# A change to a kernel

A Trainium2 kernel in raw Bass for eight cores. Each change is traced through the code before it is run; then its result is given, and at the end why.

## The inputs

From the reference program:

~~~python
D_MODEL = 1024
BATCH = 1
SEQ = 4096
DEPTH = 1
GRID_W = 64
CTX_LEN = 256
D_MIX = D_MODEL
D_A = D_MIX // 2
D_B = D_MIX - D_A
CHUNK = 128
SGU_GROUPS = 4
SGU_CH = D_A // SGU_GROUPS
NA_HEAD_DIM = 64
NA_HEADS = D_B // NA_HEAD_DIM
WIN_R = 8
WIN_C = 16
D_IN = 3 * D_A + 4 * D_B
BRANCH_WIDTHS = (D_A, D_A, D_A, D_B, D_B, D_B, D_B)
SPLIT_POINTS = tuple(int(s) for s in np.cumsum(BRANCH_WIDTHS)[:-1])
KV_START = 3 * D_A + D_B
KV_END = 3 * D_A + 3 * D_B
EPS = 1e-6
NEG_INF = -1e30
kernel_name = "hybrid_sgu_natten_prefix_block"
_drawn_inputs = setup_inputs
def setup_inputs(seed: int = 0) -> dict:
    key = jax.random.key(seed)
    ks = jax.random.split(key, 16)
    f32 = jnp.float32
    nrm = lambda k, shape: jax.random.normal(k, shape, dtype=f32)
    return {
        "x": nrm(ks[0], (BATCH, SEQ, D_MODEL)),
        "c": nrm(ks[1], (BATCH, D_MODEL)),
        "ctx": nrm(ks[2], (BATCH, CTX_LEN, D_MODEL)),
        "c_ctx": nrm(ks[3], (D_MODEL,)),
        "w_ada": nrm(ks[4], (DEPTH, D_MODEL, 3 * D_MODEL)) * (0.5 * D_MODEL ** -0.5),
        "b_ada": nrm(ks[5], (DEPTH, 3 * D_MODEL)) * 0.02,
        "norm_g": 1.0 + 0.02 * nrm(ks[6], (DEPTH, D_MODEL)),
        "w_in": nrm(ks[7], (DEPTH, D_MODEL, D_IN)) * D_MODEL ** -0.5,
        "sgu_norm_g": 1.0 + 0.02 * nrm(ks[8], (DEPTH, D_A)),
        "w_spatial": nrm(ks[9], (DEPTH, SGU_GROUPS, CHUNK, CHUNK)) * CHUNK ** -0.5,
        "b_spatial": nrm(ks[10], (DEPTH, SGU_GROUPS, CHUNK)) * 0.02,
        "q_norm_g": 1.0 + 0.02 * nrm(ks[11], (DEPTH, NA_HEAD_DIM)),
        "k_norm_g": 1.0 + 0.02 * nrm(ks[12], (DEPTH, NA_HEAD_DIM)),
        "rpb": nrm(ks[13], (DEPTH, NA_HEADS, 2 * WIN_R - 1, 2 * WIN_C - 1)) * 0.02,
        "w_out": nrm(ks[14], (DEPTH, D_MIX, D_MODEL)) * D_MIX ** -0.5,
    }
def setup_inputs(seed=0):
    import zlib
    import numpy as np
    out = dict(_drawn_inputs(seed))
    spreads = {}
    factors = {'ctx': 5.773,
     'b_ada': 6.379,
     'norm_g': 8.0,
     'sgu_norm_g': 8.0,
     'b_spatial': 8.0,
     'q_norm_g': 8.0,
     'k_norm_g': 8.0,
     'rpb': 8.0}
    for name, (base, spread) in spreads.items():
        noise = np.random.default_rng([zlib.crc32(name.encode()), seed]).standard_normal(out[name].shape)
        drawn = base * np.exp(spread * noise) if base else spread * noise
        out[name] = __import__('jax').numpy.asarray(drawn.astype(out[name].dtype))
    for name, factor in factors.items():
        out[name] = (out[name] * factor).astype(out[name].dtype)
    return out
~~~

## The kernel

This version passes the check below. Parts that the changes do not touch are left out, as marked.

~~~python
from contextlib import ExitStack
import numpy as np
import concourse.bass as bass
from concourse import mybir
F32 = mybir.dt.float32
F32R = mybir.dt.float32r
ACT = mybir.ActivationFunctionType
ALU = mybir.AluOpType
AX = mybir.AxisListType
CORES = 8
P = 128
D = 1024
KT = D // P
SEQ, CTX = 4096, 256
DA = 512
GROUPS = 4
H, DH = 8, 64
GW = 64
ROWS = SEQ // GW // CORES
OWN = ROWS * GW
OT = OWN // P
WR, WC = 8, 16
RPR, RPC = 2 * WR - 1, 2 * WC - 1
SLOTS = 2 * ROWS
LT = SLOTS * GW // P
TILES = LT + CTX // P
GR, HC = 4, 32
NG = OWN // P
KR, KC = GR + WR - 1, HC + WC // 2
LAT = KR * KC
KEYS = LAT + CTX
CR = 3
CHUNKS = [(r * KC, min(CR, KR - r) * KC) for r in range(0, KR, CR)] + [(LAT, P), (LAT + P, P)]
LC = len(CHUNKS) - 2
TR = KR + GR - 1
TPAD = HC - WC // 2
TW = RPC + 2 * TPAD + 1
ITEMS = NG * H
EPS = 1e-6
MASKED = 1e30
HIGHEST = 3.0e38
FIRST = OT
# ... lines 43 to 49 stand in the diff
SRING = 4
PARTS = ((0, 0), (0, 1), (1, 0))
V_STORES = 4
NKV, NIN, NW = 2 * KT, 7 * KT, 9 * KT
C_NORM, C_SHIFT, C_SCALE, C_GATE, C_COND, C_GQ, C_GK, NCOL = (*(i * KT for i in range(5)), 6 * KT, 6 * KT + 1, 6 * KT + 2)
SLOT_OF = [GR + 2 * i for i in range(OT)] + [0, 2, GR + ROWS, GR + ROWS + 2]
B_MOD, QUADS = 4, 4
B_SUMS, B_FIRST = (0, 1, 2, 3), 5
B_RSTD = 4
B_TURN = (1, 2, 3)
FIRST_K, FIRST_V = (7, 5, 0, 1), (6, 2, 3)
COL_BANKS, TOK_BANKS = (0, 1, 2, 3), (4, 5, 6, 7)
B_SCORE = (2, 0)
# ... lines 63 to 68 stand in the diff
def k_bank(t):
    return FIRST_K[t] if t < FIRST else (7 if t % 2 else 5)
# ... lines 71 to 74 left out
    return late.index((t, job)) if (t, job) in late else t - 1 if job == "k" else None
def turn_bank(t):
    return B_TURN[(t + 1) % 3]
def build_program(nc):
# ... lines 79 to 85 left out
    wmod_d = inp("w_mod", [KT, P, 2 * D])
# ... lines 87 to 95 left out
    table_d = nc.dram_tensor("bias_tables", [NG, HC, H * TR, KC], F32, kind="Internal").ap()
    es = ExitStack()
    def sb(name, shape, dt=F32, stack=es):
        return stack.enter_context(nc.sbuf_tensor(name, shape, dt))
    def overlay(name, *stages):
        made, most = [], 0
        for stage in stages:
            with ExitStack() as here:
                made.append([sb(n, s, dt, here) for n, s, dt in stage])
            most = max(most, sum(int(np.prod(s[1:])) for _, s, _ in stage))
        sb(name, [P, most])
        return made
    def sem(name):
        return es.enter_context(nc.semaphore(name))
# ... lines 110 to 113 left out
    cond_tanh, pick = sb("cond_tanh", [P, 2 * KT]), sb("pick", [P, 2])
    gq = sb("gq_scaled", [P, 1])
    a_col, b_col = (sb(n, [P, 2, KT]) for n in ("a_col", "b_col"))
    minus_half, ones = sb("minus_half", [P, 16]), sb("ones", [P, 2])
# ... lines 118 to 121 left out
    bias, mask = [sb(f"bias{i}", [P, KEYS]) for i in range(BRING)], [sb(f"mask{i}", [P, LAT]) for i in range(2)]
    w_a = sb("w_a", [P, KT, 2, DA], F32R)
    raw = [sb(f"w_raw{i}", [P, DA]) for i in range(RAW)]
# ... lines 125 to 145 stand in the diff
        [("x_cols", [P, KT, P], F32), ("hf0", [P, GROUPS * P], F32), ("hf1", [P, GROUPS * P], F32)]
        + [(n, [P, KT, P], F32R) for n in ("s_hi0", "s_hi1", "s_lo0", "s_lo1")]
        + [("v_sb0", [P, DA], F32), ("v_sb1", [P, DA], F32)],
        [("spread_pad", [P, OT * DA], F32), ("gate_cond", [P, D], F32), ("gate_tanh", [P, D], F32),
         ("branch_pad", [P, 2 * OWN], F32), ("w_gate0", [P, D], F32), ("w_gate1", [P, D], F32)],
# ... lines 151 to 169 stand in the diff
    gate_cond_in = sem("gate_cond_in")
    x_in = [sem(f"x_in{i}") for i in range(2)]
    x_first_in = [sem(f"x_first_in{i}") for i in range(KT // 2)]
    wmod_in = [sem(f"w_mod_in{i}") for i in range(3)]
    raw_in = [sem(f"w_raw_in{i}") for i in range(RAW)]
# ... lines 175 to 178 left out
    bias_in = [sem(f"bias_in{i}") for i in range(BRING)]
# ... lines 180 to 183 left out
        sem(n) for n in ("consts_ready", "cond_tanhed", "cond_cleared", "cond_made", "picked", "pick_made"))
    mods_summed, mods_taken, mods_turned, cols_made = (
        sem(n) for n in ("mods_summed", "mods_taken", "mods_turned", "cols_made"))
# ... lines 187 to 195 stand in the diff
    squared, summed, meaned, rooted, qk_normed = (sem("qk_squared"), sem("qk_summed"), sem("qk_meaned"),
# ... lines 197 to 204 left out
    branch_used = sem("branch_used")
    ga_done, ga_tanhed, ga_silued, outa_made, outa_rounded = (
        sem("ga_done"), sem("ga_tanhed"), sem("ga_silued"), sem("outa_made"), sem("outa_rounded"))
    gate_tanhed, gate_cond_ready, gate_used, gate_summed, gate_spread, gate_made = (
        sem(n) for n in ("gate_tanhed", "gate_cond_ready", "gate_used", "gate_summed",
                         "gate_spread", "gate_made"))
# ... lines 211 to 226 left out
    def split_count(n):
# ... lines 228 to 234 stand in the diff
        ks = slice(4 * half, 4 * half + 4)
        return s_hi[t % 2][:, ks], s_lo[t % 2][:, ks]
    def three_products(bank, left, right, first, last):
        nc.tensor.matmul(bank, left[0], right[0], start=first, stop=False)
        nc.tensor.matmul(bank, left[0], right[1], start=False, stop=False)
        return nc.tensor.matmul(bank, left[1], right[0], start=False, stop=last)
    def key_places(t):
        at = SLOT_OF[t] * GW if t < LT else SLOTS * GW + (t - LT) * P
        hi, lo = (k_T[:, part, :, at:at + P] for part in range(2))
        return banks[:, turn_bank(t)].rearrange("p (h c) -> p h c", h=H // 2), hi, lo
    def query_piece(t, row):
        groups, at = slice(t // 2 * 2, t // 2 * 2 + 2), slice(2 * (t % 2) + row, P, GR)
        src = banks[:, TOK_BANKS[t]].rearrange("p (h r b c) -> p h r b c", h=H // 2, r=2, b=2)[:, :, row]
        return src, *(q[:, part, :, groups, at] for part in range(2))
    def group_tokens(ap, g):
        rg, half = divmod(g, 2)
        rows = ap[:, :, rg * GR * GW:(rg + 1) * GR * GW].rearrange("p a (r c) -> p a r c", c=GW)
        return rows[:, :, :, half * HC:(half + 1) * HC]
    with es, nc.Block() as block:
        @block.sync
        def _(sp):
            def load_x(t):
                if t >= FIRST + 2:
                    sp.wait_ge(x_squared, t - FIRST - 1)
                sp.dma_start(x_place(t)[:], x_d[t]).then_inc(x_arrived(t)[0], 16)
            def load_first(i):
                sp.dma_start(x_T[:, 2 * i:2 * i + 2].rearrange("p k c -> p (k c)"), x_first_d[i]
                             ).then_inc(x_first_in[i], 16)
            def load_columns(t):
                if t > FIRST:
                    sp.wait_ge(h_made, h_seq(t, 0))
# ... lines 266 to 273 stand in the diff
                sp.dma_start(raw[n % RAW][:], w_d[n]).then_inc(raw_in[n % RAW], 16)
            def store_v(t):
                sp.wait_ge(v_copied, t + 1)
                for half in range(2):
# ... lines 278 to 292 stand in the diff
            load_x(FIRST + 2)
# ... lines 294 to 296 left out
            for t in range(LATE, TILES):
# ... lines 298 to 303 left out
                if t - LATE < NG:
                    g = t - LATE
                    at = g // 2 * (H * TR * TW) + TPAD + WC - 1 - g % 2 * (WC // 2)
# ... lines 307 to 317 left out
            for b in range(2):
                sp.wait_ge(v_out[b], V_STORES * 16 * LT // 2)
            def load_gate(k):
                if k >= 2:
                    sp.wait_ge(gate_used, k - 1)
                sp.dma_start(w_gate[k % 2][:], wgate_d[k]).then_inc(wgate_in[k % 2], 16)
            def load_values(g, j):
                if g == 0 and j == 0:
# ... lines 326 to 332 stand in the diff
                rows = slice(GR * rg + CR * j, GR * rg + min(CR * (j + 1), KR))
                sp.dma_start(v_win[g % 2][j][0:CHUNKS[j][1], :], v_d[half, rows].rearrange("r c d -> (r c) d")
                             ).then_inc(vwin_in[g % 2][j], 16)
            def load_bias(t):
                if t >= BRING:
                    sp.wait_ge(added, t - BRING + 1)
                g, h = divmod(t, H)
                rows = bass.AP(table_d.tensor, (g * HC * H * TR + h * TR + GR - 1) * KC,
# ... lines 341 to 352 left out
            for n in range(NKV + KT, NIN):
# ... lines 354 to 356 left out
                if n == first_u:
                    sp.wait_ge(table_out, 16 * NG)
# ... lines 359 to 362 left out
                if n == first_u + BRING + 2:
                    load_mask(1)
                if n >= NIN - LC:
# ... lines 366 to 384 stand in the diff
            for n in range(NIN + KT + RAW, NW):
                load_w(n)
            for r in range(2 * OT):
                i, half = divmod(r, 2)
                sp.wait_ge(result_ready, r + 1)
# ... lines 390 to 394 left out
        def _(pool):
# ... lines 396 to 425 left out
            def split_w(n):
                pool.wait_ge(w_hi, n + 1)
                w = w_slot(n)
                nc.gpsimd.tensor_tensor(w[:, 1, :], raw[n % RAW][:], w[:, 0, :].bitcast(F32), ALU.subtract
                                        ).then_inc(w_split_pool, 1)
# ... lines 431 to 438 left out
            def mask_bias(t):
                g, b = t // H, t % BRING
                pool.wait_ge(bias_in[b], 16 * (t // BRING + 1))
# ... lines 442 to 455 stand in the diff
            def spread_rstd(t):
# ... lines 457 to 461 left out
            def tile_product(t, bank, weights, k):
                rows = slice(t * P, (t + 1) * P) if t < OT else slice(0, P)
# ... lines 464 to 466 left out
            def turn_heads(i, bank):
                pe.wait_ge(qk_normed, i + 1)
                for k in range(H // 2):
                    at = slice(k * P, (k + 1) * P)
                    last = nc.tensor.transpose(banks[:, bank, at], qkn[i % 2][:, at], ident[:])
                last.then_inc(turned, 1)
            def turn_keys(t):
# ... lines 474 to 478 left out
                    pe.wait_ge(turned_split, t - 2)
# ... lines 480 to 509 stand in the diff
            for t in range(FIRST):
                last = nc.tensor.transpose(banks[:, B_FIRST, t * P:(t + 1) * P],
                                           x_rstd[:, t:t + 1].to_broadcast([P, P]), ident[:])
            last.then_inc(first_spread, 1)
            turn_mods(0)
            for j in range(KT):
                pe.wait_ge(h_split, j + 1)
# ... lines 517 to 530 stand in the diff
                pe.wait_ge(qk_normed, t - 1 if t >= FIRST + 2 else FIRST_K.index(k_bank(t)) + 1)
                for k in range(KT):
                    last = tile_product(t, k_bank(t), w_a, k)
# ... lines 534 to 609 left out
            def score(u):
                g, pair = divmod(u, PAIRS)
                rg, half = divmod(g, 2)
                if u:
                    pe.wait_ge(added, 2 * u)
                else:
                    pe.wait_ge(ua_gelued, GROUPS)
                    pe.wait_ge(turned_split, TILES + OT)
                    pe.wait_ge(gate_made, 1)
                latent = [k_T[:, part, pair, 0:SLOTS * GW].rearrange("p (r c) -> p r c", c=GW)[
                    :, GR * rg:GR * rg + KR, half * TPAD:half * TPAD + KC] for part in range(2)]
                context = [k_T[:, part, pair, SLOTS * GW:] for part in range(2)]
                for keys, first, size in ((latent, -LAT, LAT), (context, 0, CTX)):
                    for q_part, k_part in PARTS:
                        for parity in range(2):
                            rows = slice(parity * DH, (parity + 1) * DH)
                            at = B_SCORE[parity] * DA + DA + first
                            last = nc.tensor.matmul(bank_pairs[:, at:at + size], q[rows, q_part, pair, g, :],
                                                    keys[k_part][rows], start=(q_part + k_part == 0), stop=(q_part == 1))
                last.then_inc(scored, 1)
            def turn_probs(t):
                pe.wait_ge(exped, t + 1)
                if t == 0:
                    pe.wait_ge(ga_silued, 2)
                else:
                    pe.wait_ge(p_copied_a, t)
                    pe.wait_ge(p_copied_d, t)
                for j, (first, n) in enumerate(CHUNKS):
                    at = B_PT * DA + j * P
                    last = nc.tensor.transpose(bank_pairs[0:n, at:at + P], scores[t % SRING][:, first:first + n], ident[:])
                last.then_inc(p_turned, 1)
# ... lines 641 to 661 left out
            def turn_denominators(g):
# ... lines 663 to 667 left out
                for a in range(GROUPS):
                    at = slice(a * P, (a + 1) * P)
                    last = nc.tensor.transpose(banks[:, B_O[1 - g % 2], at], rden[:, at], ident[:])
                last.then_inc(recip_turned, 1)
            def out_products(i, half, second):
                rows = slice(i * P, (i + 1) * P)
# ... lines 674 to 685 left out
            def between_gates(step):
                if step == 2:
# ... lines 688 to 698 stand in the diff
                if u % PAIRS == 0:
                    turn_denominators(u // PAIRS - 1)
            turn_probs(ITEMS - 2)
            pe.wait_ge(added, ITEMS)
            pe.wait_ge(branch_used, 2 * GROUPS)
# ... lines 704 to 723 left out
        def _(act):
            def round_w(n):
                act.wait_ge(raw_in[n % RAW], 16 * (n // RAW + 1))
                if n >= NKV + KT:
                    before, k = divmod(n - NKV - KT, KT)
                    if k < KT - 1 or n >= NIN + KT:
                        act.wait_ge(w_used, (KT - 1) * before + k + 1)
                    else:
                        act.wait_ge((q_done, gb_done, va_done, ua_done, ga_done)[before], GROUPS)
                elif n >= NKV:
                    act.wait_ge(k_done, TILES)
                nc.scalar.activation(w_slot(n)[:, 0, :], raw[n % RAW][:], ACT.Copy).then_inc(w_hi, 1)
# ... lines 736 to 741 left out
            def take_mods(j):
# ... lines 743 to 758 stand in the diff
                act.wait_ge(cols_made, j + 1)
                nc.scalar.activation(act_hi[:, j, 0:FIRST * P], x_T[:, j], ACT.Identity, scale=a_col[:, 0, j:j + 1],
                                     bias=b_col[:, 0, j:j + 1]).then_inc(h_rounded, 1)
            def round_h(t, half):
# ... lines 763 to 766 left out
                for k in range(4):
                    j, at = 4 * half + k, slice(k * P, (k + 1) * P)
# ... lines 769 to 781 left out
            def copy_v(t):
# ... lines 783 to 785 left out
                nc.scalar.activation(v_sb[t % 2][:] if t < LT else v_ctx[:, t - LT, :], banks[:, v_bank(t)],
                                     ACT.Copy).then_inc(v_copied, 1)
            def round_keys(t):
                act.wait_ge(turned, t + 1)
                src, hi, _ = key_places(t)
                nc.scalar.activation(hi, src, ACT.Identity, scale=cols[:, C_GK:C_GK + 1]).then_inc(turned_hi, 1)
            def round_queries(t):
                act.wait_ge(turned, TILES + t + 1)
                for row in range(2):
# ... lines 795 to 813 stand in the diff
            square_heads(1)
# ... lines 815 to 864 left out
            for t in range(OT):
# ... lines 866 to 872 left out
                for g in range(GROUPS):
                    at = slice(g * P, (g + 1) * P)
# ... lines 875 to 889 left out
            def exp_item(t):
                act.wait_ge(added, t + 1)
                g, h = divmod(t, H)
                if g >= 2 and h == 0:
                    act.wait_ge(recip_ready, g - 1)
                s = t % SRING
                nc.scalar.activation(scores[s][:], scores[s][:], ACT.Exp, scale=-1.0,
                                     bias=least[:, s:s + 1], accum_out=den[:, g % 2, h:h + 1]
# ... lines 898 to 906 stand in the diff
                                     banks[0:rows, B_PT].rearrange("p (j c) -> p j c", j=LC), ACT.Copy
                                     ).then_inc(p_copied_a, 1)
            def tanh_gate(c):
                act.wait_ge(ga_done, c + 1)
                act.wait_ge(branch_used, c + 1)
                nc.scalar.activation(branch[c][:], banks[:, TOK_BANKS[c]], ACT.Tanh, scale=0.5
                                     ).then_inc(ga_tanhed, 1)
            def round_outa(c):
# ... lines 915 to 934 stand in the diff
                    nc.scalar.activation(group_tokens(act_hi[:, 4:8], g), group_tokens(sg_T[:], g), ACT.Copy
                                         ).then_inc(outb_rounded, 1)
            act.wait_ge(outb_made, NG)
# ... lines 938 to 942 left out
        def _(dve):
            def split_w(n):
                dve.wait_ge(w_hi, n + 1)
                w = w_slot(n)
                nc.vector.tensor_tensor(w[:, 1, :], raw[n % RAW][:], w[:, 0, :].bitcast(F32), ALU.subtract
                                        ).then_inc(w_split, 1)
# ... lines 949 to 997 left out
            def split_queries(t):
                dve.wait_ge(turned_hi, TILES + t + 1)
                for row in range(2):
                    src, hi, lo = query_piece(t, row)
                    for b in range(2):
                        last = nc.vector.scalar_tensor_tensor(
                            out=lo[:, :, b], in0=src[:, :, b], scalar=gq[:], in1=hi[:, :, b].bitcast(F32),
# ... lines 1005 to 1027 stand in the diff
                nc.vector.tensor_scalar(hf[j % 2][:], x_T[:, j], a_col[:, 0, j:j + 1], b_col[:, 0, j:j + 1],
                                        ALU.mult, ALU.add).then_inc(h_made, 1)
                dve.wait_ge(h_made, j + 1)
# ... lines 1031 to 1036 stand in the diff
            nc.vector.scalar_tensor_tensor(out=cond_st[:, :, 0:2].rearrange("p k c -> p c k"), in0=halves(cond_tanh[:]),
                                           scalar=1.0, in1=halves(cols[:, C_COND:C_COND + 2 * KT]), op0=ALU.add,
                                           op1=ALU.mult).then_inc(cond_made, 1)
# ... lines 1040 to 1043 left out
            nc.vector.tensor_scalar(pick[:], pick[:], 0.5, None, ALU.mult).then_inc(pick_made, 1)
            dve.wait_ge(cols_in, 16)
# ... lines 1046 to 1065 stand in the diff
            mean_x(FIRST)
            mean_x(FIRST + 1)
# ... lines 1068 to 1188 left out
            def add_bias(t):
                dve.wait_ge(scored, t // 2 + 1)
                dve.wait_ge(bias_ready, t + 1)
                if t == 0:
                    dve.wait_ge(bias_cleared, BRING)
                if t >= SRING:
                    dve.wait_ge(p_turned, t - SRING + 1)
                at, s = B_SCORE[t % 2] * DA + DA - LAT, t % SRING
                nc.vector.tensor_tensor_reduce(
                    out=scores[s][:], in0=bank_pairs[:, at:at + KEYS], in1=bias[t % BRING][:], scale=1.0,
                    scalar=HIGHEST, op0=ALU.add, op1=ALU.min, accum_out=least[:, s:s + 1]
# ... lines 1200 to 1208 stand in the diff
                                      ).then_inc(p_copied_d, 1)
            def silu_gate(c):
                dve.wait_ge(ga_tanhed, c + 1)
                nc.vector.scalar_tensor_tensor(out=branch[c][:], in0=branch[c][:], scalar=1.0,
                                               in1=banks[:, TOK_BANKS[c]], op0=ALU.add, op1=ALU.mult
                                               ).then_inc(ga_silued, 1)
            def split_outa(c):
# ... lines 1216 to 1231 stand in the diff
                    dve.wait_ge(recip_turned, g)
# ... lines 1233 to 1243 left out
            def gate_outputs(g):
# ... lines 1245 to 1247 left out
                nc.vector.tensor_tensor(out, by_group(B_O[g % 2]), out, ALU.mult).then_inc(outb_made, 1)
            def split_outputs(g):
                dve.wait_ge(outb_rounded, g + 1)
# ... lines 1251 to 1264 stand in the diff
                    gate_outputs(t // H - 1)
# ... lines 1266 to 1273 left out
            for r in range(2 * OT):
                i, half = divmod(r, 2)
                at = slice(half * DA, (half + 1) * DA)
# ... lines 1277 to 1289 left out
    rows = SEQ // GW
# ... lines 1291 to 1317 left out
    both = lambda v: np.tile(f(v)[0], 2)[:, None]
# ... lines 1319 to 1322 left out
    w_mod = f(w_ada)[0][:, :2 * D].reshape(KT, P, 2, KT, P).transpose(3, 1, 0, 2, 4).reshape(KT, P, 2 * D)
# ... lines 1324 to 1327 left out
    weights = np.concatenate([np.stack([k_b, v_b], axis=1).reshape(2 * KT, P, DA), q_b, g_b, v_a, u_a, g_a, out])
# ... lines 1329 to 1336 left out
    for core in range(CORES):
        slots = [SLOT_OF[t] + r for t in range(LT) for r in range(2)]
        tiles = x2[[grid_row(core, s) for s in slots]].reshape(LT, P, D)
        rows = np.concatenate([tiles, ctx2])
# ... lines 1341 to 1352 left out
~~~

## The check

Each version is built for the chip and then run in the instruction-level simulator with its race detector on. The run must end, and the outputs must be finite and agree with the reference within bounds. A version can fail by a data race, a semaphore race, a deadlock, NaN or inf, wrong values, a read of memory that it has not written, or a refusal by the build. The simulator fills memory that was never written with NaN and refuses most reads of bytes that still belong to an earlier tile. The race detector takes semaphore waits and drains, with what follows from them, as order. Queue order serves between TensorE's matmuls and transposes, except in the row-tile case below; on another engine it does not order a compute instruction's write after an earlier compute instruction's read, whatever the distance. It also counts as data races, when nothing orders them, two engines on one PSUM bank and 32-partition quadrant, reads included; two matmuls from different row tiles of one tiling mode into one bank and quadrant; and two Pool instructions in which different Q7 cores both read or both write the same 16 partitions, the cores being counted from each operand's start partition. A wait on an engine's compute instruction covers its earlier compute instructions. Most reads of SBUF or PSUM bytes last written under another tensor's name are refused, padding included.

## Change 1, to the kernel above

~~~diff
--- before.py
+++ after.py
@@ -43,7 +43,7 @@
 LATE = FIRST - 1
 RAW = 4
 EARLY_SUMS = 2
-LATE_WEIGHTS = 7
+RAMP = 6
 BRING = 4
 PAIRS = 8 // 2
 PRING = 4
@@ -63,6 +63,8 @@
 B_PT, B_O = 4, (6, 7)
 B_OUT = ((2, 3), (0, 1), (4, 5), (6, 7))
 HALF = KT // 2
+GROUPED = ((0,), (1,), (2, 3), (4, 5), (6, 7))
+SUM_AT = {0: 1, 1: 1, 3: 0, 5: 0}
 STEPS = [[(k, c) for c in range(4)] for k in range(HALF)] + [[(k, c) for k in range(HALF, KT)] for c in range(4)]
 QUERY_TURNS = {0: (0, 1), 1: (2,), 3: (3,)}
 POOL_SPLITS = range(NKV + 2 * KT, NKV + 3 * KT)
@@ -125,21 +127,22 @@
     act_hi, act_lo = sb("act_hi", [P, KT, OWN], F32R), sb("act_lo", [P, KT, OWN], F32R)
     v_ctx = sb("v_ctx", [P, CTX // P, DA])
     gate_bc = sb("gate_bc", [P, D])
-    (*w_mod, x_T), (k_T,) = overlay(
-        "at_keys", [(f"w_mod{i}", [P, KT, 2 * P], F32) for i in range(3)] + [("x_T", [P, KT, FIRST * P], F32)],
+    (w_mod, x_T), (k_T,) = overlay(
+        "at_keys", [("mod_blocks", [P, 3, KT, 2 * P], F32), ("x_T", [P, KT, FIRST * P], F32)],
         [("k_T", [P, 2, H // 2, SLOTS * GW + CTX], F32R)])
-    (w_b,), (q, *more_scores), out_bufs = overlay(
+    (w_b,), (q, *more), out_bufs = overlay(
         "at_queries", [("w_b", [P, KT, 2, DA], F32R)],
-        [("q", [P, 2, H // 2, NG, P], F32R)] + [(f"scores{i}", [P, KEYS], F32) for i in range(2, SRING)],
+        [("q", [P, 2, H // 2, NG, P], F32R)] + [(f"scores{i}", [P, KEYS], F32) for i in range(2, SRING)]
+        + [(f"p_T{i}", [P, len(CHUNKS), P], F32) for i in range(2)],
         [(f"x_res{i}", [P, D], F32) for i in range(OT)] + [(f"result{i}", [P, DA], F32) for i in range(4)])
     x_res, result = out_bufs[:OT], out_bufs[OT:]
     x_t, (sg_T,) = overlay("at_silu", [(f"x_t{i}", [P, D], F32) for i in range(2)],
                            [("silu_gT", [P, GROUPS, OWN], F32)])
     (cond_st, *mod_part), (qkn0, qkn1, _, squares), at_scores = overlay(
-        "at_scores", [("cond_st", [P, KT, P // QUADS], F32)] + [(f"mod_part{i}", [P, 2 * P], F32) for i in range(2)],
+        "at_scores", [("cond_st", [P, KT, P // QUADS], F32)] + [(f"mod_part{i}", [P, 4 * P], F32) for i in range(2)],
         [("qkn0", [P, DA], F32), ("qkn1", [P, DA], F32), ("context_pad", [P, D], F32), ("squares", [P, DA], F32)],
         [(f"scores{i}", [P, KEYS], F32) for i in range(2)])
-    qkn, scores = (qkn0, qkn1), (*at_scores, *more_scores)
+    qkn, scores = (qkn0, qkn1), (*at_scores, *more[:2])
     (_, squares_T, rstd_bc), streaming, spreading, gating, attending = overlay(
         "at_stream",
         [("first_pad", [P, 2 * D], F32), ("squares_T", [P, KT, FIRST * P], F32), ("rstd_bc", [P, FIRST * P], F32)],
@@ -151,19 +154,18 @@
         [("v_gate", [P, OT, DA], F32), ("mixed", [P, GROUPS, OWN], F32)]
         + [(f"branch{c}", [P, OWN], F32) for c in range(GROUPS)],
         [(f"v_win{i}", [P, DA], F32) for i in range(LC)]
-        + [("p_T0", [P, len(CHUNKS), P], F32), ("p_T1", [P, len(CHUNKS), P], F32)]
         + [(f"v_win{LC + i}", [P, DA], F32) for i in range(LC)]
-        + [("stream_pad", [P, DA], F32), ("rden", [P, DA], F32)])
+        + [("stream_pad", [P, GROUPS * OWN], F32), ("rden", [P, DA], F32)])
     x_cols, hf0, hf1, s_hi0, s_hi1, s_lo0, s_lo1, v_sb0, v_sb1 = streaming
     hf, s_hi, s_lo, v_sb = (hf0, hf1), (s_hi0, s_hi1), (s_lo0, s_lo1), (v_sb0, v_sb1)
     gate_cond, gate_tanh, w_gate = spreading[1], spreading[2], spreading[4:6]
     v_gate, mixed, branch = gating[0], gating[1], gating[2:]
-    p_T, v_win, rden = attending[LC:LC + 2], (attending[:LC], attending[LC + 2:LC + 2 + LC]), attending[-1]
+    v_win, rden = (attending[:LC], attending[LC:2 * LC]), attending[-1]
     (junk,), (ws_T, bs_bc, sgu_bc), late_p_T = overlay(
         "at_spatial", [("junk", [P, D], F32)],
         [("ws_T", [P, GROUPS, P], F32), ("bs_bc", [P, GROUPS, P], F32), ("sgu_bc", [P, DA], F32)],
         [(f"p_T{i}", [P, len(CHUNKS), P], F32) for i in (2, 3)])
-    p_T = (*late_p_T, *p_T)
+    p_T = (*late_p_T, *more[2:])
     banks = es.enter_context(nc.psum_tensor("banks", [P, 8, DA], F32))
     bank_pairs = banks[:].rearrange("p b c -> p (b c)")
     cols_in, spatial_in = sem("cols_in"), sem("spatial_in")
@@ -187,9 +189,8 @@
     w_hi, w_split, w_split_pool, w_used = sem("w_hi"), sem("w_split"), sem("w_split_pool"), sem("w_used")
     x_squared, x_meaned, x_rooted = sem("x_squared"), sem("x_meaned"), sem("x_rooted")
     columns_in, rstd_spread = sem("x_columns_in"), sem("x_rstd_spread")
-    ones_ready, even_squared, odd_squared, pair_added, first_summed, first_meaned, first_rooted = (
-        sem(n) for n in ("ones_ready", "even_squared", "odd_squared", "pair_added", "first_summed", "first_meaned",
-                         "first_rooted"))
+    ones_ready, first_squared, first_added, first_summed, first_meaned, first_rooted = (
+        sem(n) for n in ("ones_ready", "first_squared", "first_added", "first_summed", "first_meaned", "first_rooted"))
     first_spread, first_taken, x_scaled = sem("first_spread"), sem("first_taken"), sem("x_scaled")
     h_made, h_rounded, h_split = sem("h_made"), sem("h_rounded"), sem("h_split")
     k_done, v_done, q_done = sem("k_done"), sem("v_done"), sem("q_done")
@@ -228,7 +229,12 @@
         if n in POOL_SPLITS:
             return w_split_pool, n - POOL_SPLITS.start + 1
         return w_split, n + 1 - (len(POOL_SPLITS) if n >= POOL_SPLITS.stop else 0)
-    mod_places = banks[:, B_MOD, 2 * P:2 * P + 2], banks[:, B_MOD, 2 * P + 2:2 * P + 4]
+    def group_of(j):
+        return next(i for i, group in enumerate(GROUPED) if j in group)
+    def mod_places(j):
+        at = 4 * GROUPED[group_of(j)].index(j)
+        return banks[:, B_MOD, at:at + 2], banks[:, B_MOD, at + 2:at + 4]
+    late_splits = {RAMP + 2 + 2 * k: NIN + RAW + k for k in range(2 * HALF)}
     def h_seq(t, half):
         return KT + 2 * (t - FIRST) + half
     def h_parts(t, half):
@@ -266,8 +272,8 @@
                 sp.dma_start(x_cols[:], x_cols_d[t - FIRST]).then_inc(columns_in, 16)
             def load_mod(j):
                 if j >= 3:
-                    sp.wait_ge(mods_summed, j - 2)
-                sp.dma_start(w_mod[j % 3][:].rearrange("p k c -> p (k c)"), wmod_d[j]).then_inc(wmod_in[j % 3], 16)
+                    sp.wait_ge(mods_summed, group_of(j - 3) + 1)
+                sp.dma_start(w_mod[:, j % 3].rearrange("p k c -> p (k c)"), wmod_d[j]).then_inc(wmod_in[j % 3], 16)
             def load_w(n):
                 if n >= RAW:
                     sp.wait_ge(*split_count(n - RAW))
@@ -278,15 +284,24 @@
                     for r in range(2):
                         at = r * GW + half * TPAD
                         sp.dma_start(v_d[half, SLOT_OF[t] + r], v_sb[t % 2][at:at + KC, :]).then_inc(v_out[t % 2], 16)
+            for i in range(2):
+                load_first(i)
             sp.dma_start(cols[:], cols_d).then_inc(cols_in, 16)
-            for i in range(KT // 2):
+            for i in range(2, KT // 2):
                 load_first(i)
             load_mod(0)
-            for j in range(KT):
-                load_w(2 * j)
-                load_w(2 * j + 1)
-                if j + 1 < KT:
-                    load_mod(j + 1)
+            for n in range(2):
+                load_w(n)
+            load_mod(1)
+            for n in range(2, 4):
+                load_w(n)
+            load_mod(2)
+            for j in range(3, KT):
+                load_mod(j)
+                load_w(2 * j - 2)
+                load_w(2 * j - 1)
+            for n in range(2 * KT - 2, 2 * KT):
+                load_w(n)
             load_x(FIRST)
             load_columns(FIRST)
             load_x(FIRST + 1)
@@ -326,7 +341,6 @@
                     sp.wait_ge(mix_done, OT)
                 elif g == 1 and j == 0:
                     sp.wait_ge(outa_made, GROUPS)
-                    sp.wait_ge(branch_used, 2 * GROUPS)
                 elif g >= 2:
                     sp.wait_ge(summed_v, PAIRS * (g - 1))
                 rg, half = divmod(g, 2)
@@ -366,19 +380,16 @@
                     load_values(0, n - NIN + LC)
             for n in range(NIN, NIN + BRING):
                 load_w(n)
+            late_loads = {t + BRING + 1: n for t, n in late_splits.items()}
             for t in range(BRING, ITEMS):
                 g, h = divmod(t, H)
                 load_bias(t)
-                if t >= BRING + 2 and t < BRING + 2 + HALF:
-                    load_w(NIN + HALF + t - BRING - 2)
-                if g == 1 and h >= LC:
-                    load_values(1, h - LC)
-                if g >= 2 and h < LC:
+                if t in late_loads:
+                    load_w(late_loads[t])
+                if g and h < LC:
                     load_values(g, h)
                 if h == 2 and 1 < g + 1 < NG:
                     load_mask(g + 1)
-                if 2 * H + LC <= t < 2 * H + LC + RAW:
-                    load_w(NIN + KT + t - 2 * H - LC)
             sp.wait_ge(scored, ITEMS // 2)
             for i in range(OT):
                 sp.dma_start(x_res[i][:], x_d[i]).then_inc(xres_in, 16)
@@ -442,14 +453,20 @@
                 pool.wait_ge(mask_in[g % 2], 16 * (g // 2 + 1))
                 nc.gpsimd.tensor_tensor(bias[b][:, 0:LAT], mask[g % 2][:], bias[b][:, 0:LAT],
                                         ALU.subtract).then_inc(bias_ready, 1)
-            for t in range(BRING):
-                mask_bias(t)
-            for c in range(GROUPS):
+            def mix_gate(c):
                 pool.wait_ge(ga_silued, c + 1)
                 pool.wait_ge(branch_used, GROUPS)
                 nc.gpsimd.tensor_tensor(branch[c][:], branch[c][:], mixed[:, c, :], ALU.mult
                                         ).then_inc(outa_made, 1)
-            for t in range(BRING, ITEMS):
+            for t in range(BRING):
+                mask_bias(t)
+            mix_gate(0)
+            mask_bias(BRING)
+            mask_bias(BRING + 1)
+            for c in range(1, GROUPS):
+                mix_gate(c)
+                mask_bias(BRING + 1 + c)
+            for t in range(BRING + 1 + GROUPS, ITEMS):
                 mask_bias(t)
         @block.tensor
         def _(pe):
@@ -480,30 +497,36 @@
                 turn_heads(t, turn_bank(t))
             pe.wait_ge(ident_ready, 1)
             pe.wait_ge(ones_ready, 1)
-            for i in range(KT // 2):
-                pe.wait_ge(pair_added, i + 1)
-                for t in range(FIRST):
-                    last = nc.tensor.matmul(banks[:, B_SUMS[t], 0:2], squares_T[:, 2 * i, t * P:(t + 1) * P],
-                                            ones[:], start=(i == 0), stop=(i == KT // 2 - 1))
+            pe.wait_ge(first_added, KT - 1)
+            for t in range(FIRST):
+                last = nc.tensor.matmul(banks[:, B_SUMS[t], 0:2], squares_T[:, 0, t * P:(t + 1) * P], ones[:],
+                                        start=True, stop=True)
             last.then_inc(first_summed, 1)
-            def sum_mods(j):
-                if j == 0:
+            def sum_mods(i):
+                group = GROUPED[i]
+                if i == 0:
                     pe.wait_ge(cond_made, 1)
                 else:
-                    pe.wait_ge(cols_made, j)
-                pe.wait_ge(wmod_in[j % 3], 16 * (j // 3 + 1))
+                    pe.wait_ge(cols_made, group[0])
+                for j in group:
+                    pe.wait_ge(wmod_in[j % 3], 16 * (j // 3 + 1))
+                places = sorted(j % 3 for j in group)
+                slots = slice(places[0], places[-1] + 1, max(places[-1] - places[0], 1))
                 for k in range(KT):
                     rows = slice(k % QUADS * (P // QUADS), (k % QUADS + 1) * (P // QUADS))
-                    last = nc.tensor.matmul(banks[rows, B_MOD, 0:2 * P], cond_st[:, k, :], w_mod[j % 3][:, k, :],
-                                            start=(k < QUADS), stop=(k >= KT - QUADS))
+                    last = nc.tensor.matmul(banks[rows, B_MOD, 0:2 * P * len(group)], cond_st[:, k, :],
+                                            w_mod[:, slots, k, :], start=(k < QUADS), stop=(k >= KT - QUADS))
                 last.then_inc(mods_summed, 1)
-            def turn_mods(j):
-                if j == 0:
+            def turn_mods(i):
+                if i == 0:
                     pe.wait_ge(pick_made, 1)
-                pe.wait_ge(mods_taken, j + 1)
-                for s in range(2):
-                    last = nc.tensor.matmul(mod_places[s], mod_part[j % 2][:, s * P:(s + 1) * P], pick[:],
-                                            start=True, stop=True)
+                pe.wait_ge(mods_taken, i + 1)
+                places = sorted(j % 3 for j in GROUPED[i])
+                for j in GROUPED[i]:
+                    for s in range(2):
+                        at = (2 * places.index(j % 3) + s) * P
+                        last = nc.tensor.matmul(mod_places(j)[s], mod_part[i % 2][:, at:at + P], pick[:],
+                                                start=True, stop=True)
                 last.then_inc(mods_turned, 1)
             sum_mods(0)
             pe.wait_ge(first_rooted, 1)
@@ -517,14 +540,14 @@
                 for weights, first_banks, done in ((w_a, FIRST_K, k_done), (w_b, FIRST_V, v_done)):
                     pe.wait_ge(w_split, 2 * j + 1 + int(weights is w_b))
                     for t, bank in enumerate(first_banks):
+                        if weights is w_a and j in SUM_AT:
+                            if t == SUM_AT[j]:
+                                sum_mods(group_of(j + 1))
+                            if t == SUM_AT[j] + 2:
+                                turn_mods(group_of(j + 1))
                         last = tile_product(t, bank, weights, j)
                         if j == KT - 1:
                             last.then_inc(done, 1)
-                        if j + 1 < KT and weights is w_a:
-                            if t == 1:
-                                sum_mods(j + 1)
-                            if t == FIRST - 1:
-                                turn_mods(j + 1)
                     if j == KT - 1 and weights is w_a:
                         spread_rstd(FIRST)
             def keys(t):
@@ -688,11 +711,18 @@
                     spread_gate()
                 if step == 3:
                     score(0)
+                if step == HALF:
+                    score(1)
+                if step == HALF + 2:
+                    turn_probs(0)
+                    score(2)
             block_of_products(NKV + 4 * KT, TOK_BANKS, False, lambda c: pe.wait_ge(mix_biased, c + 1), ga_done,
                               between_gates)
             for u in range(1, ITEMS // 2):
-                score(u)
-                turn_probs(2 * u - 2)
+                if u > 2:
+                    score(u)
+                if u > 1:
+                    turn_probs(2 * u - 2)
                 if u >= 2:
                     sum_values(u - 2)
                 turn_probs(2 * u - 1)
@@ -743,16 +773,16 @@
                 act.wait_ge(mods_summed, j + 1)
                 if j >= 2:
                     act.wait_ge(mods_turned, j - 1)
-                nc.scalar.activation(mod_part[j % 2][:], banks[:, B_MOD, 0:2 * P], ACT.Copy).then_inc(mods_taken, 1)
+                part = slice(0, 2 * P * len(GROUPED[j]))
+                nc.scalar.activation(mod_part[j % 2][:, part], banks[:, B_MOD, part], ACT.Copy).then_inc(mods_taken, 1)
             def tanh_cond():
                 act.wait_ge(cols_in, 16)
                 nc.scalar.activation(cond_tanh[:], cols[:, C_COND:C_COND + 2 * KT], ACT.Tanh, scale=0.5
                                      ).then_inc(cond_tanhed, 1)
-            def square_even(i):
-                act.wait_ge(x_first_in[i], 16)
-                nc.scalar.activation(squares_T[:, 2 * i], x_T[:, 2 * i], ACT.Square).then_inc(even_squared, 1)
+            def square_first(j):
+                act.wait_ge(x_first_in[j // 2], 16)
+                nc.scalar.activation(squares_T[:, j], x_T[:, j], ACT.Square).then_inc(first_squared, 1)
             def take_first():
-                act.wait_ge(first_spread, 1)
                 nc.scalar.activation(rstd_bc[:], banks[:, B_FIRST], ACT.Copy).then_inc(first_taken, 1)
             def round_first_h(j):
                 act.wait_ge(x_scaled, j + 1)
@@ -795,19 +825,22 @@
                     src, hi, _ = query_piece(t, row)
                     last = nc.scalar.activation(hi, src, ACT.Identity, scale=gq[:])
                 last.then_inc(turned_hi, 1)
+            for j in range(HALF):
+                square_first(j)
             tanh_cond()
-            for i in range(KT // 2):
-                square_even(i)
+            for j in range(HALF, KT):
+                square_first(j)
             take_mods(0)
             round_w(0)
-            take_first()
             for j in range(KT):
                 if j:
                     round_w(2 * j)
                 round_first_h(j)
+                if j == 0:
+                    take_first()
                 round_w(2 * j + 1)
-                if j + 1 < KT:
-                    take_mods(j + 1)
+                if j in SUM_AT:
+                    take_mods(group_of(j + 1))
             square_x(FIRST)
             square_x(FIRST + 1)
             square_heads(0)
@@ -898,9 +931,7 @@
                                      ).then_inc(exped, 1)
             def copy_probs(t):
                 act.wait_ge(p_turned, t + 1)
-                if 2 <= t < PRING:
-                    act.wait_ge(outa_made, t)
-                elif t >= PRING:
+                if t >= PRING:
                     act.wait_ge(summed_v, (t - PRING) // 2 + 1)
                 rows = CHUNKS[0][1]
                 nc.scalar.activation(p_T[t % PRING][0:rows, 0:LC, :],
@@ -915,20 +946,29 @@
                 act.wait_ge(outa_made, c + 1)
                 act.wait_ge(ga_done, GROUPS)
                 nc.scalar.activation(act_hi[:, c, :], branch[c][:], ACT.Copy).then_inc(outa_rounded, 1)
-            for k in range(HALF):
-                round_w(n + k)
             for t in range(2):
                 exp_item(t)
-            for c in range(GROUPS):
+            tanh_gate(0)
+            for t in range(2, 4):
+                exp_item(t)
+            for c in range(1, 3):
                 tanh_gate(c)
-            for t in range(2, ITEMS + 2):
+            copy_probs(0)
+            exp_item(4)
+            tanh_gate(3)
+            copy_probs(1)
+            exp_item(5)
+            for t in range(2, RAMP - 2):
+                copy_probs(t)
+            for t in range(RAMP, ITEMS + 2):
                 copy_probs(t - 2)
                 if t < ITEMS:
                     exp_item(t)
-                if t - 2 < GROUPS:
-                    round_outa(t - 2)
-                if 0 <= t - LATE_WEIGHTS < HALF:
-                    round_w(NIN + HALF + t - LATE_WEIGHTS)
+                c, odd = divmod(t - RAMP, 2)
+                if c < GROUPS and not odd:
+                    round_outa(c)
+                if c < 2 * HALF and odd:
+                    round_w(NIN + c)
                 if t >= H + 5 and t % H == 5:
                     g = t // H - 1
                     act.wait_ge(outb_made, g + 1)
@@ -1005,23 +1045,24 @@
                             op0=ALU.mult, op1=ALU.subtract)
                 last.then_inc(turned_split, 1)
             def make_cols(j):
-                dve.wait_ge(mods_turned, j + 1)
-                shift, scale = mod_places
+                dve.wait_ge(mods_turned, group_of(j) + 1)
+                shift, scale = mod_places(j)
                 nc.vector.tensor_scalar(b_col[:, :, j], shift, cols[:, C_SHIFT + j:C_SHIFT + j + 1], None, ALU.add)
                 nc.vector.tensor_scalar(a_col[:, :, j], scale, scale1[:, j:j + 1],
                                         cols[:, C_NORM + j:C_NORM + j + 1], ALU.add, ALU.mult).then_inc(cols_made, 1)
-            def add_squares(i):
-                dve.wait_ge(x_first_in[i], 16)
-                nc.vector.tensor_tensor(squares_T[:, 2 * i + 1], x_T[:, 2 * i + 1], x_T[:, 2 * i + 1], ALU.mult
-                                        ).then_inc(odd_squared, 1)
-                dve.wait_ge(even_squared, i + 1)
-                dve.wait_ge(odd_squared, i + 1)
-                nc.vector.tensor_tensor(squares_T[:, 2 * i], squares_T[:, 2 * i], squares_T[:, 2 * i + 1], ALU.add
-                                        ).then_inc(pair_added, 1)
+            def add_squares(j):
+                if j > 1:
+                    dve.wait_ge(first_added, j - 1)
+                dve.wait_ge(first_squared, j + 1)
+                nc.vector.tensor_tensor(squares_T[:, 0], squares_T[:, 0], squares_T[:, j], ALU.add).then_inc(first_added, 1)
             def scale_x(j):
                 if j == 0:
+                    dve.wait_ge(first_spread, 1)
+                    rows = banks[:, B_FIRST]
+                else:
                     dve.wait_ge(first_taken, 1)
-                nc.vector.tensor_tensor(x_T[:, j], x_T[:, j], rstd_bc[:], ALU.mult).then_inc(x_scaled, 1)
+                    rows = rstd_bc[:]
+                nc.vector.tensor_tensor(x_T[:, j], x_T[:, j], rows, ALU.mult).then_inc(x_scaled, 1)
             def make_first_h(j):
                 dve.wait_ge(x_scaled, j + 1)
                 dve.wait_ge(cols_made, j + 1)
@@ -1031,6 +1072,8 @@
                 dve.wait_ge(h_rounded, j + 1)
                 nc.vector.tensor_tensor(act_lo[:, j, 0:FIRST * P], hf[j % 2][:], act_hi[:, j, 0:FIRST * P].bitcast(F32),
                                         ALU.subtract).then_inc(h_split, 1)
+            for j in range(1, HALF):
+                add_squares(j)
             dve.wait_ge(cond_tanhed, 1)
             dve.wait_ge(cond_cleared, 1)
             halves = lambda ap: ap.rearrange("p (c k) -> p c k", c=2)
@@ -1046,20 +1089,22 @@
             nc.vector.tensor_scalar(scale1[:], cols[:, C_SCALE:C_SCALE + KT], 1.0, None, ALU.add)
             nc.vector.tensor_scalar(gq[:], cols[:, C_GQ:C_GQ + 1], -DH ** -0.5, None, ALU.mult
                                     ).then_inc(consts_ready, 1)
-            for i in range(KT // 2):
-                add_squares(i)
+            for j in range(HALF, KT):
+                add_squares(j)
             dve.wait_ge(first_summed, 1)
             nc.vector.tensor_scalar(x_meansq[:, 0:FIRST], banks[:, B_SUMS[0]:B_SUMS[-1] + 1, 0], 1.0 / D, EPS, ALU.mult, ALU.add
                                     ).then_inc(first_meaned, 1)
+            split_w(0)
             dve.wait_ge(consts_ready, 1)
-            make_cols(0)
-            split_w(0)
             scale_x(0)
             for j in range(KT):
                 if j:
                     split_w(2 * j)
+                if j in (0, 1) or j % 2 == 0:
                     make_cols(j)
                 make_first_h(j)
+                if j > 1 and j % 2 == 0:
+                    make_cols(j + 1)
                 split_w(2 * j + 1)
                 if j + 1 < KT:
                     scale_x(j + 1)
@@ -1200,9 +1245,7 @@
                 ).then_inc(added, 1)
             def copy_probs(t):
                 dve.wait_ge(p_turned, t + 1)
-                if 2 <= t < PRING:
-                    dve.wait_ge(outa_made, t)
-                elif t >= PRING:
+                if t >= PRING:
                     dve.wait_ge(summed_v, (t - PRING) // 2 + 1)
                 nc.vector.tensor_copy(p_T[t % PRING][:, LC:, :],
                                       banks[:, B_PT + 1, 0:CTX].rearrange("p (j c) -> p j c", j=2)
@@ -1216,16 +1259,20 @@
                 dve.wait_ge(outa_rounded, c + 1)
                 nc.vector.tensor_tensor(act_lo[:, c, :], branch[c][:], act_hi[:, c, :].bitcast(F32), ALU.subtract
                                         ).then_inc(branch_used, 1)
-            for k in range(HALF):
-                split_w(n + k)
             for t in range(2):
                 add_bias(t)
-            for c in range(GROUPS):
+            silu_gate(0)
+            for t in range(2, 4):
+                add_bias(t)
+            for c in range(1, 3):
                 silu_gate(c)
-            for t in range(2, 2 + GROUPS):
-                add_bias(t)
-                copy_probs(t - 2)
-                split_outa(t - 2)
+            copy_probs(0)
+            add_bias(4)
+            copy_probs(1)
+            add_bias(5)
+            silu_gate(3)
+            for t in range(2, RAMP - 2):
+                copy_probs(t)
             def invert(g):
                 dve.wait_ge(exped, H * (g + 1))
                 if g:
@@ -1251,14 +1298,17 @@
                 nc.vector.tensor_tensor(group_tokens(act_lo[:, 4:8], g), group_tokens(sg_T[:], g),
                                         group_tokens(act_hi[:, 4:8], g).bitcast(F32), ALU.subtract
                                         ).then_inc(outb_split, 1)
-            for t in range(2 + GROUPS, ITEMS + 2):
+            for t in range(RAMP, ITEMS + 2):
                 if t < ITEMS:
                     add_bias(t)
                 if t % H == 0:
                     invert(t // H - 1)
                 copy_probs(t - 2)
-                if 1 <= t - LATE_WEIGHTS <= HALF:
-                    split_w(NIN + HALF + t - LATE_WEIGHTS - 1)
+                c, odd = divmod(t - RAMP - 1, 2)
+                if 0 <= c < GROUPS and not odd:
+                    split_outa(c)
+                if t - RAMP >= 2 and c < 2 * HALF and odd:
+                    split_w(NIN + c)
                 if t >= H + 2 and t % H == 2:
                     scale_gate(t // H - 1)
                 if t >= H + 4 and t % H == 4:
~~~

### Trace

1. The hunks in order, without judgement.
- Constants: `RAMP = 6`, `GROUPED`, `SUM_AT`; `LATE_WEIGHTS` goes.
- SBUF: the three `w_mod` tiles become one `mod_blocks`; `mod_part` doubles to 512 words. `p_T0` and `p_T1` move into `at_queries`; `stream_pad` grows.
- Semaphores: `even_squared`, `odd_squared`, `pair_added` become `first_squared`, `first_added`. `mod_places` becomes a function of j in bank 4.
- SP: new load order; `load_mod` waits by group; values of group 1 load at h < LC without a `branch_used` wait; late weights follow `late_splits`.
- Pool: `mix_gate` interleaves with `mask_bias`.
- PE: one square sum; grouped `sum_mods` and `turn_mods`, placed before the tile product; `score(1)`, `turn_probs(0)`, `score(2)` move into the gate block.
- ACT: `square_first`; `take_first` loses its wait and moves behind `round_first_h(0)`; the item ramp is reordered.
- DVE: chained `add_squares`; `scale_x(0)` reads `banks[:, B_FIRST]` directly; `make_cols` comes in pairs; the ramp is reordered.

2. Space and the slot slice. In `at_queries`, `w_b` takes 8*2*512 = 8192 words. The new stage takes q 2*4*4*128 = 4096, two scores of 696 and two p_T of 6*128 = 768: 7024 words, so the overlay does not grow. For `GROUPED[2] = (2, 3)`, the places are [0, 2] and the slice is `slice(0, 3, 2)`: j=3 comes first, j=2 second. `turn_mods` takes `2 * places.index(j % 3) + s`, so j=2 reads columns 256 to 511 of `mod_part`. Group (4, 5) gives slice(1, 3, 1), and (6, 7) gives slice(0, 2, 1). A single group gives step max(0, 1) = 1. Two blocks write 512 fp32 columns, exactly one PSUM bank. The arithmetic agrees.

3. Is bank 4 overwritten before its columns are read? `sum_mods(2)` waits `cols_made` >= 2, `sum_mods(3)` >= 4, `sum_mods(4)` >= 6. DVE makes cols 0, 1, then 2 and 3 in trip j=2, and 4 and 5 in trip j=4. PE reaches `sum_mods(3)` at j=3, t=0 and `sum_mods(4)` at j=5, t=0. Each count is reached, and the DVE reads of the old places are covered. The quadrant groups start with k < 4 and accumulate with k >= 4, as zero regions per quadrant require.

4. Can the load order block? `load_mod(3)` waits `mods_summed` >= 1; `load_mod(4)` >= 2, met in PE trip j=0 with weights 0 to 5 already queued. `load_mod(5)` and `load_mod(6)` wait for 3, met at j=1 once mods 2 and 3 have arrived. `load_mod(7)` waits for 4, met at j=3, t=0, which needs `w_split` 7; weights up to 11 precede it. The wait values of slot 0 are 16, 32, 48 for j = 0, 3, 6. No cycle shows.

5. The squares. ACT writes `squares_T[:, j]`, DVE waits `first_squared` >= j+1 and, for j > 1, `first_added` >= j-1, so the chain through `squares_T[:, 0]` is ordered; PE waits for 7, the number of adds. Every source slice has a writer, and both inputs are in SBUF from partition 0.

6. `take_first` now has no wait. Who orders its read of bank 5 after the spread transposes? `round_first_h(0)` ahead of it waits `x_scaled` >= 1, and `scale_x(0)` waits `first_spread`. The wait also puts ACT's read after DVE's read of bank 5, so those two readers do not collide. The front side is closed.

7. What about the back side, the next writer of bank 5? `FIRST_K = (7, 5, 0, 1)`, so the key product t=1 of j=0 writes bank 5 with start set. Earlier, `scale_x(0)` waited `first_taken` before any `h_made`, hence `h_split` 1 implied that the copy was over. Now the only wait on `first_taken`, `else: dve.wait_ge(first_taken, 1)`, is first met in `scale_x(1)`.

The waits PE passes in trip j=0 before that product are these:
- `h_split` >= 1. DVE issues that split after `h_rounded` >= 1, which `round_first_h(0)` increments. `take_first` is the ACT instruction after it, so its completion is not implied.
- `w_split` >= 1, from `split_w(0)`, which DVE issues even before `scale_x(0)`.
- At t=1, `sum_mods(1)`: `cols_made` >= 1 from `make_cols(0)`, and `wmod_in[1]` >= 16 from a DMA with no wait on ACT.
- `turn_mods(1)` waits `mods_taken` >= 2, which ACT reaches after `take_first`. It stands at t = SUM_AT[0] + 2 = 3, behind the bank 5 product at t=1.

`scale_x(1)` on DVE comes after `split_w(1)`. PE needs `w_split` 2 only for the w_b sweep, after all four key products. No chain leads from `take_first` to PE's write.

8. Could a hidden line close it? Lines 464 to 466 inside `tile_product` are left out. Its printed callers place their waits outside it, and nothing printed there concerns `first_taken`. The loop itself is printed in full.

9. Does distance help? The t=0 product and eight sums lie between, so the copy of 512 columns may well finish in time. The check takes semaphores as order, not duration. The PSUM page of the Trainium skill asks that PSUM be guarded by bank and quadrant with semaphores, because a TensorE write and a ScalarE read there collide.

10. The late ramp, briefly. `score(1)` needs `added` 2, and DVE begins with items 0 and 1. `score(2)` needs `added` 4, behind `silu_gate(0)`, whose gate product ends with step 4. `turn_probs(0)` needs `ga_silued` 2, fed by step 5. `add_bias(4)` and `add_bias(5)` need `p_turned` 1 and 2, and `copy_probs(0)` precedes the second on both engines. No cycle is found, though where exactly `between_gates` is called is not printed. `late_splits` gives weights 60 to 67 at t = 8, 10, ..., 22; DVE's odd slots t - 7 = 1, 3, ... give the same t, with the same `NIN + c` ordering for the first splits.

11. Weighing. The arithmetic of the grouped modulation and the late ramp hold on what is printed. The removed `first_taken` wait before `scale_x(0)` ordered ACT's read of bank 5 ahead of PE's first key product there, and with `take_first` now behind `round_first_h(0)` nothing replaces it. This lies early and does not depend on data. The forecast is a data race on PSUM bank 5 between `take_first` and `tile_product(1, 5, w_a, 0)`.

Verdict before the run: it fails with a data race (chance of passing: 6 in 100).

### Result

The version failed with a data race.

~~~text
PsumBankConflict: PSUM bank conflict (core 0): PE WRITE(banks) and the earlier Activation READ(banks) both use PSUM bank 5, partitions 0-31, and nothing orders them: the earlier instruction is Activation instruction #13 and engine PE is only synchronized with Activation instructions through #12.
Prior Instruction I-2908 : ACT Activation out=[dt.float32@rstd_bc_set:[[512, 128], [1, 512]]] in=[dt.float32@banks_set+2560:[[4096, 128], [1, 512]], 0, 1, 0] func=ActivationFunctionType.Copy  update:S[first_taken]++1
Current Instruction I-659 :  PE Matmult out=[dt.float32@banks_set+2560:[[4096, 128], [1, 512]]] in=[dt.float32r@w_a_set:[[8192, 128], [1, 512]], dt.float32r@act_hi_set+128:[[4096, 128], [1, 128]]] start_tensor_calc=True stop_tensor_calc=False tile_size=(128, 128) tile_position=(0, 0) 
~~~

## Trying a fix

Step 7 of the trace found this fault: the unordered Activation read, instruction #13, is `take_first` copying bank 5 into `rstd_bc`, and I-659 is `tile_product(1, 5, w_a, 0)`. PE's sync reaches only #12. PE itself must wait for `first_taken` there; DVE's early `scale_x(0)` can stay.

~~~diff
--- before.py
+++ after.py
@@ -541,4 +541,6 @@
                     pe.wait_ge(w_split, 2 * j + 1 + int(weights is w_b))
                     for t, bank in enumerate(first_banks):
+                        if weights is w_a and j == 0 and bank == B_FIRST:
+                            pe.wait_ge(first_taken, 1)
                         if weights is w_a and j in SUM_AT:
                             if t == SUM_AT[j]:
~~~

The wait puts the copy's completion before the first key product in bank 5, and queue order carries it to later ones. ACT reaches `take_first` after `round_first_h(0)`, which needs only the first scaling and `make_cols(0)`, both fed by PE work already issued, so no cycle forms. No count or space changes. The remaining risk is a second fault in the late ramp, where the call place of `between_gates` is not printed and `sum_values` is only partly printed. Chance of passing: 82 in 100.

The patched version passed the check.

The pass confirms that the `first_taken` wait closes the race and that the full check finds no other fault; the patched version was not run on a chip. The patch cures by real order. Its wait stands ahead of `sum_mods(1)`, so PE holds those eight matmuls as well as the bank 5 product until `take_first` is done. "PE itself must wait" is too strong: `dve.wait_ge(first_taken, 1)` before the first h split would also do. `sum_values` is called "only partly printed"; its definition is wholly left out.

## Why change 1 failed

The rule, from the check and the PSUM page of the Trainium skill: accesses by two engines to one bank and quadrant must be ordered, here by a semaphore wait or what follows from one, reads included. Before the change, `scale_x(0)` waited for `first_taken`, so PE's wait on `h_split` 1 implied that the copy was done. On a chip such an overlap raises `PSUM_COLLISION` and spoils the read; the distance might hide it (not run).

The trace in hindsight. Steps 6 and 7 decided it, and both hold: the front side of the copy is ordered and its back side was not. Step 8 left open the unprinted lines of `tile_product`; the result settles that they hold no covering wait. The call place of `between_gates`, left open in step 10, is not printed; the patched version's pass shows only that the late ramp gave no fault in the simulator. No second fault was named.

To carry over. When a wait on a PSUM reader is dropped or moved later, find the next access to that bank and quadrant by any other engine, and check that some order ahead of it, direct or through other waits, still covers the reader.
